# A change to a kernel

A Trainium2 kernel in raw Bass. Each change is traced through the code before it is run; then its result is given, and at the end why.

## The inputs

From the reference program:

~~~python
D_MODEL = 1024
BATCH = 1
SEQ = 512
DEPTH = 1
DEC_BATCH = 8
DEC_SEQ = 4
PAST_LEN = 2048
PAGE_SIZE = 128
N_META = 16
MLA_HEADS = 8
QK_NOPE = 64
QK_ROPE = 32
V_DIM = 64
Q_RANK = 256
KV_RANK = 128
ROPE_THETA = 10000.0
Q_BLOCK = 128
SM_SCALE = (QK_NOPE + QK_ROPE) ** -0.5
ML_HEADS = 4
ML_DH = 128
ML_W = ML_HEADS * ML_DH
CHUNK = 64
MLA_W = MLA_HEADS * V_DIM
MIX_W = MLA_W + ML_W
O_CQ = 0
O_CKV = O_CQ + Q_RANK
O_KR = O_CKV + KV_RANK
O_MQ = O_KR + QK_ROPE
O_MK = O_MQ + ML_W
O_MV = O_MK + ML_W
O_MO = O_MV + ML_W
O_G = O_MO + ML_W
IN_W = O_G + 2 * ML_HEADS
PEER_HEADS = 8
N_KEYS = 128
N_EXPERTS = N_KEYS * N_KEYS
PEER_DQ = 256
PEER_TOPK = 16
PEER_BLOCK = 256
DN_ALPHA = (2.0 * DEPTH) ** 0.25
DN_BETA = (8.0 * DEPTH) ** -0.25
EPS = 1e-5
kernel_name = "hymba_mla_mlstm_peer_step"
~~~

The reference program's inputs, by name, type and shape:

~~~text
x_prompt: float32 [1, 512, 1024]
x_sample: float32 [8, 4, 1024]
cache_ckv: float32 [1, 160, 128, 128]
cache_kpe: float32 [1, 160, 128, 32]
page_table: int32 [8, 16]
state_C: float32 [1, 8, 4, 128, 128]
state_n: float32 [1, 8, 4, 128]
state_m: float32 [1, 8, 4]
meta_tokens: float32 [16, 1024]
ln_in_g: float32 [1024]
ln_in_b: float32 [1024]
w_in: float32 [1, 1024, 2472]
b_gates: float32 [1, 8]
q_norm_g: float32 [1, 256]
w_qb: float32 [1, 256, 768]
kv_norm_g: float32 [1, 128]
w_kvb: float32 [1, 128, 1024]
mh_norm_g: float32 [1, 512]
w_o: float32 [1, 1024, 1024]
ln1_g: float32 [1, 1024]
ln1_b: float32 [1, 1024]
w_pq: float32 [1, 1024, 2048]
sub_keys: float32 [1, 8, 2, 128, 128]
expert_u: float32 [1, 16384, 1024]
expert_v: float32 [1, 16384, 1024]
ln2_g: float32 [1, 1024]
ln2_b: float32 [1, 1024]
~~~

## The kernel

This version passes the check below. Parts that the changes do not touch are left out, as marked.

~~~python
from contextlib import ExitStack
import concourse.bass as bass
from concourse import mybir
ALU = mybir.AluOpType
ACT = mybir.ActivationFunctionType
F32 = mybir.dt.float32
F32R = mybir.dt.float32r
I32 = mybir.dt.int32
U32 = mybir.dt.uint32
AX = mybir.AxisListType.X
D = 1024
KD = D // 128
NS = 32
SB, SS = 8, 4
NPR = 528
NT = NS + NPR
TR = 112
TI = NT // TR
HALF = NT // 2
NH, NOPE, ROPE, VD = 8, 64, 32, 64
MH, DH = 4, 128
QR, KVR = 256, 128
SM_SCALE = float((NOPE + ROPE) ** -0.5)
PAGES, PAGE = 16, 128
PH, NK, TOPK = 8, 128, 16
ALPHA = float(2.0 ** 0.25)
BIG = 1e30
EC = 32
ROUNDS = NK // EC
PT = (256, NT - 256)
T0 = (0, PT[0])
PM = max(PT)
PAIR = tuple(n // (EC // 2) for n in PT)
GTS = tuple((n - n // 2, n // 2) for n in PAIR)
GTM = max(map(max, GTS))
RECORD = KVR + PAGE + PAGE // 4
Z0W = QR + KVR + ROPE + 2 * MH
CONSTS = dict(ident=128, iota=128, ones=128, mask=TI * NT, ltd0=TR, ltdc=TR, lt01=TR, smask=SB * NS, sellast=128,
              lsel=NS, selb=SB, lastb=SB, pmask=1, cos=TI * 16, sin=TI * 16)
VECS = dict(qg=QR, kvg=KVR, mhg=MH * DH, bg=2 * MH, m0=TI * MH)
def offsets(table, at=0):
    out = {}
    for name, n in table.items():
        out[name] = (at, n)
        at += n
    return out, at
CO, C_END = offsets(CONSTS)
VO, V_END = offsets(VECS, C_END)
SMALL = V_END
XT0 = 5504
BODY = XT0 + KD * NT
def build(nc, x, consts, vecs, lnin, ln1, ln2, w_in, w_qb, w_uk, w_uv, w_o, w_pq, sub_keys,
          eu, ev, cache, pages, ct0, nt0,
          o_y, o_ckv, o_kpe, o_c, o_n, o_m, o_cs, o_ns):
    with ExitStack() as ctx:
        lo = ctx.enter_context(nc.sbuf_tensor("lo", [128, BODY], F32))
        ps = ctx.enter_context(nc.psum_tensor("ps", [128, 8, 512], F32))
        ptab = ctx.enter_context(nc.sbuf_tensor("ptab", [1, SB * PAGES], I32))
        def sem(name):
            return ctx.enter_context(nc.semaphore(name))
        ghr = ctx.enter_context(nc.sbuf_tensor("ghr", [TR, NK], F32R))
        mixer = ExitStack()
        hi = mixer.enter_context(nc.sbuf_tensor("hi", [128, 52900 - BODY], F32))
        mixer.close()
        def view(off, *dims, rows=128, r0=0):
            n = 1
            for d in dims:
                n *= d
            a = lo[r0:r0 + rows, off:off + n] if off < BODY else hi[r0:r0 + rows, off - BODY:off - BODY + n]
            if len(dims) == 1:
                return a
            if len(dims) == 2:
                return a.rearrange("p (a b) -> p a b", a=dims[0])
            if len(dims) == 3:
                return a.rearrange("p (a b c) -> p a b c", a=dims[0], b=dims[1])
            return a.rearrange("p (a b c d) -> p a b c d", a=dims[0], b=dims[1], c=dims[2])
        def const(name, *dims, rows=128):
            off, n = (CO | VO)[name]
            return view(off, *(dims or (n,)), rows=rows)
        ident, iota, ones = const("ident"), const("iota"), const("ones")
        mask = const("mask", TI, NT, rows=TR)
        smask = const("smask", SB, NS, rows=NS)
        cos, sin = const("cos", TI, 16, rows=TR), const("sin", TI, 16, rows=TR)
        small_at = [SMALL]
        def small(*dims, rows=TR):
            n = 1
            for d in dims:
                n *= d
            v = view(small_at[0], *dims, rows=rows)
            small_at[0] += n
            assert small_at[0] <= XT0
            return v
        st6 = small(MH, 6)
# ... lines 94 to 97 left out
        gat = small(TI, 2 * MH)
        gabs, glog = small(TI, MH), small(TI, MH)
        lf, cum, cs = small(TI, MH), small(TI, MH), small(TI, MH)
        mm, mabs, nm = small(TI, MH), small(TI, MH), small(TI, MH)
        emm, am = small(TI, MH), small(TI, MH)
        den, rden = small(MH), small(MH)
        mx1, nb, rsum, rrec = small(3, 1), small(3, 1), small(3, 1), small(3, 1)
        nml = small(MH, rows=128)
        wsp = small(TI, MH)
        nq = small(MH, SB, rows=NS)
        ssq = small(TI, 2)
        mx4 = small(MH)
        wss = small(MH, rows=NS)
        smx = small(4, rows=NS)
        nqs = small(MH, rows=NS)
        mlast = small(MH, rows=NS)
        hT = view(XT0, KD, NT)
        cs_bc = view(XT0, MH, NT)
        wexp = view(XT0 + MH * NT, MH, NT, rows=TR)
        H0 = BODY
        hid = view(H0, TI, D, rows=TR)
        LNV = H0 + TI * D
        lnv = view(LNV, 2, D, rows=TR)
        TT0 = LNV + 2 * D
        tt = view(TT0, 8, NT)
        MQ0 = TT0 + 8 * NT
        mqT = view(MQ0, MH, NT)
        Z0 = MQ0 + MH * NT
        z0 = view(Z0, TI, Z0W, rows=TR)
        ZK = Z0 + TI * Z0W
        zkvo = view(ZK, 3, TI, 512, rows=TR)
        zk, zv, zo = zkvo[:, 0], zkvo[:, 1], zkvo[:, 2]
        W0 = ZK + 3 * TI * 512
        wring = view(W0, 2, KD, 512)
        olT = view(W0, NH, NT)
        WQB = W0 + NH * NT
        wqb = view(WQB, 2, NH * (NOPE + ROPE))
        Q0 = W0 + 2 * KD * 512
        qnT = view(Q0, 4, NT)
        sbuf_s = [view(at, NT, rows=TR) for at in (Q0, Q0 + NT, WQB)]
        sbuf_pt = view(Q0 + 2 * NT, 2, NT, rows=TR)
        QRT = Q0 + 4 * NT
        qrT = view(QRT, 2, NT)
        QRK = QRT + 2 * NT
        qrk = view(QRK, TI, NH * ROPE, rows=TR)
        QL = QRK + TI * NH * ROPE
        qlT = view(QL, NH, NT)
        kp4 = view(QL, TI, 4, ROPE, rows=TR)
        junk = view(QL + 640, D, rows=TR)
        rtmp = view(QL + 1664, 4, TI * 16, rows=TR)
        WUK = 51876
        wuk, wuv = view(WUK, 4, 128), view(WUK + 512, NH * VD)
        ct = view(QL, MH * SB, DH)
        cach = [view(at, PAGES, RECORD) for at in (ZK, Q0, Q0 + PAGES * RECORD)]
        qs = view(LNV, SB, NH * SS)
        qrs4 = view(LNV + 256, SB, NH * SS)
# ... lines 154 to 158 left out
        rqt = view(LNV, 4, NH, 16, rows=TR)
        dg = view(XT0 + MH * NT, 2, MH, TR, rows=TR)
        vw = view(Q0, 2, MH * DH, rows=TR)
        cst = view(Q0 + 2 * NT, MH * DH + MH)
        sR = view(Q0 + 1700, MH, SB, rows=NS)
        aLb = view(Q0 + 1732, MH * SB)
        wsb = view(Q0 + 1764, MH, SB, rows=NS)
        s_p = view(XT0, PAGES * PAGE + NS, rows=NS)
        s_pt = view(XT0 + 2080, PAGES + 1, NS)
        s_mx = view(XT0 + 2080 + 544, 4, rows=NS)
        XM = Q0
        xm = view(XM, KD, NT)
        WO = MQ0
        wo = view(WO, KD, D)
        SK = XM + KD * NT
# ... lines 174 to 177 left out
        TK = MQ0
# ... lines 179 to 189 left out
        tsum = view(TK + 4608, PH, rows=TR)
        P0 = CO["mask"][0]
        pickT = view(P0, 4, NT)
        ab = view(P0 + 4 * NT, 2, PM)
        hraw = view(P0 + 4 * NT + 2 * PM, 2, PM)
        assert P0 + 4 * NT + 4 * PM <= SMALL
        def sb(name, dims, dt):
            return ctx.enter_context(nc.sbuf_tensor(name, [128] + dims, dt))
# ... lines 198 to 209 left out
        def as32(ap):
            return ap.bitcast(F32)
# ... lines 212 to 230 left out
        PIECES = ([(d, 0, PT[0], d // 2, PT[0] * (d % 2)) for d in range(KD)],
                  [(d, 0, w, d, 0) for d in range(5)] + [(5 + n, 0, rest, n, w) for n in range(3)]
                  + [(5 + n, rest, w - rest, 3 + n // 2, w + (w - rest) * (n % 2)) for n in range(3)])
        FIRST = [(i, i * TR // PAIR[0], min((i + 1) * TR // PAIR[0], EC // 2)) for i in range(3)]
        assert TR % PAIR[0] == 0
        NJ = TI * NH
        def tile(i):
            return slice(i * TR, (i + 1) * TR)
        def half(n):
            return slice(n * HALF, (n + 1) * HALF)
        def passes(n):
            return slice(T0[n], T0[n] + PT[n])
        def bc(ap, axis, n):
            return ap.unsqueeze(axis).broadcast_to(ap.shape[:axis] + [n] + ap.shape[axis:]) if isinstance(ap.shape, list) \
                else ap.unsqueeze(axis).broadcast_to(list(ap.shape[:axis]) + [n] + list(ap.shape[axis:]))
        block = ctx.enter_context(nc.Block())
        @block.sync
        def _(sp):
# ... lines 249 to 298 left out
            def expert_block(p, blk, n):
                if n is not None:
                    sp.wait_ge(s["ul_done"], n)
                sp.dma_start(uraw[p][:, :], eu[blk].rearrange("p k e -> p (k e)")).then_inc(u_in[p], 16)
                if n is not None:
                    sp.wait_ge(s["vl_done"], n)
                sp.dma_start(vraw[p][:, :], ev[blk]).then_inc(v_in[p], 16)
# ... lines 306 to 320 left out
            for i in range(TI):
                sp.wait_ge(s["ln_done"], 2 * TI + i + 1)
                sp.dma_start(o_y[tile(i), :], yt[:, i, :]).then_inc(s["out_y"], 16)
            sp.wait_ge(s["out_m"], 16)
            sp.wait_ge(s["out_y"], 16 * TI)
        @block.tensor
        def _(pe):
            pe.wait_ge(s["consts_in"], 32)
            def hidden_transposes(n):
                i = n % TI
                pe.wait_ge(s["ln_done"], n + 1)
                if n >= 2:
                    pe.wait_ge(s["ht_done"], n - 1)
                for k in range(KD):
                    last = nc.tensor.transpose(ps[:, 4 + 2 * (n % 2) + k // 4, (k % 4) * TR:(k % 4 + 1) * TR],
                                               hid[:, i, k * 128:(k + 1) * 128], ident[0:TR, 0:TR])
                last.then_inc(s["ht_ps"], 1)
# ... lines 338 to 423 left out
            def mla_scores(j):
                i, h = divmod(j, NH)
                if j >= 2:
                    pe.wait_ge(s["mla_max"], j - 1)
                o = 32 * (h % 4)
                nk = TR * (i + 1)
                for lo, hi in ((0, min(nk, 512)),) + (((512, nk),) if nk > 512 else ()):
                    out = ps[0:TR, 2 * (j % 2) + lo // 512, 0:hi - lo]
                    nc.tensor.matmul(out, qlT[:, h, tile(i)], tt[:, 0, lo:hi], start=True, stop=False)
                    last = nc.tensor.matmul(out, qrT[o:o + 32, h // 4, tile(i)], tt[o:o + 32, 1, lo:hi],
                                            start=False, stop=True, tile_position=(o, 0))
                last.then_inc(s["mla_s"], 1)
            def turn(src, i):
                for t in range(i + 1):
                    last = nc.tensor.transpose(ps[0:TR, 4 + t // 4, (t % 4) * TR:(t % 4 + 1) * TR], src[:, tile(t)],
                                               ident[0:TR, 0:TR])
                return last
            def mla_turn(j):
                pe.wait_ge(s["mla_p"], j + 1)
                if j >= 1:
                    pe.wait_ge(s["mla_pt"], j)
                turn(sbuf_s[j % 3], j // NH).then_inc(s["mla_tps"], 1)
            def mla_values(j):
                i = j // NH
                pe.wait_ge(s["mla_pt"], j + 1)
                if j >= 2:
                    pe.wait_ge(s["mla_done"], j - 1)
                for t in range(i + 1):
                    last = nc.tensor.matmul(ps[:, 6 + j % 2, 0:TR], z0[:, t, QR:QR + KVR], sbuf_pt[:, j % 2, tile(t)],
                                            start=(t == 0), stop=(t == i))
                last.then_inc(s["mla_o"], 1)
# ... lines 455 to 473 left out
            for h in range(MH):
                last = nc.tensor.transpose(ps[0:NS, 7, h * 128:(h + 1) * 128], numT[:, h, :], ident)
            last.then_inc(s["numi_ps"], 1)
            pe.wait_ge(s["inter_done"], 1)
            def ml_scores(n):
                i, h = divmod(n, MH)
                if n >= 2:
                    pe.wait_ge(s["ml_p"], n - 1)
                nk = TR * (i + 1)
                for lo, hi in ((0, min(nk, 512)),) + (((512, nk),) if nk > 512 else ()):
                    last = nc.tensor.matmul(ps[0:TR, 2 * (n % 2) + lo // 512, 0:hi - lo], mqT[:, h, tile(i)],
                                            tt[:, 4 + h, lo:hi], start=True, stop=True)
                last.then_inc(s["ml_qk"], 1)
            def ml_turn(n):
                i, h = divmod(n, MH)
                pe.wait_ge(s["ml_p"], n + 1)
                if n >= 1:
                    pe.wait_ge(s["ml_pt"], n)
                turn(wexp[:, h], i).then_inc(s["ml_tps"], 1)
            def ml_values(n):
                i, h = divmod(n, MH)
                pe.wait_ge(s["ml_pt"], n + 1)
                if i >= 1 and h == 0:
                    pe.wait_ge(s["ml_h"], i)
                for t in range(i + 1):
                    last = nc.tensor.matmul(ps[0:TR, 6, h * 128:(h + 1) * 128], sbuf_pt[:, n % 2, tile(t)],
                                            zv[:, t, h * 128:(h + 1) * 128], start=(t == 0), stop=(t == i))
                last.then_inc(s["ml_num"], 1)
            for i in range(TI):
                for h in range(MH + 2):
                    n = i * MH + h
                    if h < MH:
                        ml_scores(n)
                    if 1 <= h <= MH:
                        ml_turn(n - 1)
                    if h >= 2:
                        ml_values(n - 2)
            nc.tensor.matmul(ps[:, 7, 0:MH], const("sellast", rows=TR), mm[:, TI - 1, :], start=True, stop=True)
            nc.tensor.matmul(ps[0:NS, 7, 8:8 + MH], const("lsel", rows=NS), mm[0:NS, 0, :],
                             start=True, stop=True).then_inc(s["mlast_ps"], 1)
            pe.wait_ge(s["wsp_done"], 1)
            for i in range(TI):
                pe.wait_ge(s["vw_ready"], i + 1)
                for h in range(MH):
                    k = zk[:, i, h * 128:(h + 1) * 128]
                    nc.tensor.matmul(ps[:, 0, h * 128:(h + 1) * 128], k, vw[:, i % 2, h * 128:(h + 1) * 128],
                                     start=(i == 0 and h == 0), stop=(i == TI - 1), skip_group_check=True)
                    last = nc.tensor.matmul(ps[:, 1, h:h + 1], k, wsp[:, i, h:h + 1],
                                            start=(i == 0 and h == 0), stop=(i == TI - 1), skip_group_check=True)
                last.then_inc(s["cst_ps"], 1)
            pe.wait_ge(s["sel_ready"], 1)
            nc.tensor.matmul(ps[:, 7, 16:48], ones[0:NS, :], sR.rearrange("p h b -> p (h b)"),
                             start=True, stop=True).then_inc(s["sel_ps"], 1)
            pe.wait_ge(s["wsb_done"], 1)
            for h in range(MH):
# ... lines 529 to 618 left out
            def gates(p, g, n, n_free):
                pe.wait_ge(s["oh1_ready"], g)
                pe.wait_ge(s["oh2_ready"], g)
                if n_free is not None:
                    pe.wait_ge(s["g_done"], n_free)
                for t in range(GTS[n][p]):
                    last = nc.tensor.matmul(ps[:, 6 + t // 8, (t % 8) * 2 * EC:(t % 8 + 1) * 2 * EC], oh1[p][:, t, :],
                                            oh2[p][:, t].rearrange("p a e -> p (a e)"), start=True, stop=True)
                last.then_inc(s["g_ps"], 1)
            def up(p, n, n_u, n_free):
                pe.wait_ge(s["ul_done"], n_u)
                if n_free is not None:
                    pe.wait_ge(s["a_done"], n_free)
                for k in range(KD):
                    for a, b in ((uh, xh), (uh, xl), (ul, xh)):
                        last = nc.tensor.matmul(ps[:, 5, 0:PT[n]], a[p][:, k * 128:(k + 1) * 128], b[:, k, 0:PT[n]],
                                                start=(k == 0 and b is xh and a is uh), stop=(k == KD - 1 and a is ul))
                last.then_inc(s["s_ps"], 1)
            def down(p, n, n_h, first, last_block):
                pe.wait_ge(s["h_done"], n_h)
                pe.wait_ge(s["vl_done"], n_h)
                for a, b in ((vh, hh), (vh, hl), (vl, hh)):
                    for d, t0, m, bank, col in PIECES[n]:
                        last = nc.tensor.matmul(ps[:, bank, col:col + m], a[p][:, d * 128:(d + 1) * 128], b[p][:, t0:t0 + m],
                                                start=(first and col == 0 and a is vh and b is hh),
                                                stop=(last_block and a is vl), skip_group_check=True)
                last.then_inc(s["y_ps"], 1)
# ... lines 646 to 664 left out
                    def pair(j, first=False, last=False):
                        for p in range(2):
                            if r < 2 * ROUNDS - 1:
                                gates(p, j * 2 + (b0 + EC + p + 1), (r + 1) // ROUNDS, j * 2 + (b0 + EC + p))
                            if not (last and p == 1):
                                up(1 - p, n, j * 2 + (b0 + p + 2), j * 2 + (b0 + p + 1))
                            down(p, n, j * 2 + (b0 + p + 1), first and p == 0, last and p == 1)
# ... lines 672 to 687 left out
        def _(act):
            steps = [0]
            def step(ins):
                steps[0] += 1
                ins.then_inc(s["act_step"], 1)
                act.wait_ge(s["act_step"], steps[0])
            def copy(out, in_):
                return nc.scalar.activation(out, in_, ACT.Copy)
            def norm_roots(at):
                for i in range(TI):
                    act.wait_ge(s["var_ready"], at + i + 1)
                    nc.scalar.activation(rstd[:, i:i + 1], rs1, ACT.Sqrt).then_inc(s["std_ready"], 1)
                    if at < 2 * TI and i >= 1:
                        hidden_copies(at + i - 1)
                if at < 2 * TI:
                    hidden_copies(at + TI - 1)
            def hidden_copies(n):
                i = n % TI
                act.wait_ge(s["ht_ps"], n + 1)
                for a in range(2):
                    last = copy(hT[:, 4 * a:4 * a + 4, tile(i)],
                                ps[:, 4 + 2 * (n % 2) + a, 0:4 * TR].rearrange("p (k t) -> p k t", k=4))
                last.then_inc(s["ht_done"], 1)
# ... lines 711 to 728 left out
            for i in range(TI):
                act.wait_ge(s["tt_ps"], i + 1)
                for a in range(2):
                    last = copy(tt[:, 4 * a:4 * a + 4, tile(i)],
                                ps[:, 4 + 2 * (i % 2) + a, 0:4 * TR].rearrange("p (k t) -> p k t", k=4))
                last.then_inc(s["tt_done"], 1)
# ... lines 735 to 743 left out
            for i in range(TI):
                act.wait_ge(s["qrt_ps"], i + 1)
                copy(qrT[:, :, tile(i)], ps[:, 4 + i % 2, 0:2 * TR].rearrange("p (k t) -> p k t", k=2)).then_inc(s["qrt_done"], 1)
            act.wait_ge(s["ls_abs"], 1)
            step(nc.scalar.activation(glog, gabs, ACT.Exp, scale=-1.0))
            nc.scalar.activation(glog, glog, ACT.Ln, bias=1.0).then_inc(s["ls_log"], 1)
            for i in range(TI):
                act.wait_ge(s["dg_ps"], i + 1)
                copy(cs_bc[:, :, tile(i)], ps[:, 4 + i % 2, 0:MH * TR].rearrange("p (h t) -> p h t", h=MH))\
                    .then_inc(s["csbc_done"], 1)
            def pt_copy(i, par):
                n = min(i + 1, 4) * TR
                last = copy(sbuf_pt[:, par, 0:n], ps[0:TR, 4, 0:n])
                if i == 4:
                    last = copy(sbuf_pt[:, par, n:n + TR], ps[0:TR, 5, 0:TR])
                return last
            def mla_pt(j):
                act.wait_ge(s["mla_tps"], j + 1)
                if j >= 2:
                    act.wait_ge(s["mla_o"], j - 1)
                pt_copy(j // NH, j % 2).then_inc(s["mla_pt"], 1)
            for j in range(NJ + 2):
                if j < NJ:
                    act.wait_ge(s["mla_max"], j + 1)
                    nk = TR * (j // NH + 1)
                    nc.scalar.activation(sbuf_s[j % 3][:, 0:nk], sbuf_s[j % 3][:, 0:nk], ACT.Exp, bias=nb[:, j % 3],
                                         scale=SM_SCALE, accum_out=rsum[:, j % 3]).then_inc(s["mla_exp"], 1)
                if j >= 2:
                    mla_pt(j - 2)
            def ml_pt(n):
                act.wait_ge(s["ml_tps"], n + 1)
                if n >= 2:
                    act.wait_ge(s["ml_num"], n - 1)
                pt_copy(n // MH, n % 2).then_inc(s["ml_pt"], 1)
            for i in range(TI):
                nk = TR * (i + 1)
                act.wait_ge(s["ml_m"], i + 1)
                for h in range(MH):
                    nc.scalar.activation(wexp[:, h, 0:nk], wexp[:, h, 0:nk], ACT.Exp, bias=nm[:, i, h:h + 1]).then_inc(s["ml_w"], 1)
                nc.scalar.activation(emm[:, i, :], mabs[:, i, :], ACT.Exp, scale=-1.0)
                nc.scalar.activation(am[:, i, :], am[:, i, :], ACT.Exp).then_inc(s["ml_w"], 1)
                for h in range(MH):
                    ml_pt(i * MH + h)
                act.wait_ge(s["hvar"], i + 1)
                nc.scalar.activation(rs4, rs4, ACT.Sqrt).then_inc(s["hstd"], 1)
            act.wait_ge(s["ws_lin"], 1)
            nc.scalar.activation(wsp, wsp, ACT.Exp).then_inc(s["ws_exp"], 1)
            act.wait_ge(s["sws_lin"], 1)
            nc.scalar.activation(wss, wss, ACT.Exp).then_inc(s["sws_exp"], 1)
            for b in range(SB):
                act.wait_ge(s["sm_max"], b + 1)
                if b >= 1:
                    act.wait_ge(s["sm_tps"], b)
                step(nc.scalar.activation(s_p[:, 0:2048].rearrange("p (g q k) -> p q g k", g=PAGES, q=4),
                                          ps[0:NS, 0:4, :].rearrange("p q (g k) -> p q g k", g=PAGES), ACT.Exp,
                                          bias=smx[:, 2:3], scale=SM_SCALE, accum_out=smx[:, 0:1]))
                nc.scalar.activation(s_p[:, 2048:2080], s_p[:, 2048:2080], ACT.Exp, bias=smx[:, 2:3], scale=SM_SCALE,
                                     accum_out=smx[:, 1:2]).then_inc(s["sm_exp"], 1)
                act.wait_ge(s["sm_tps"], b + 1)
                if b >= 1:
# ... lines 804 to 806 left out
            for g in range(13):
# ... lines 808 to 810 left out
                else:
                    ins = copy(xm[:, 4:8, tile(g - 8)], ps[:, g % 4, 0:MH * TR].rearrange("p (h t) -> p h t", h=MH))
                ins.then_inc(s["xm_done"], 1)
            norm_roots(TI)
# ... lines 815 to 820 left out
            def gate_high(p, tok, r, n):
                m = GTS[r // ROUNDS][p]
                act.wait_ge(s["g_ps"], n)
                g = ps[:, 6:8, :].rearrange("p b c -> p (b c)")[:, 0:m * 2 * EC].rearrange("p (t a e) -> p t a e", t=m, a=2)
                copy(gm[r % 2][:, bass.ds(tok, m), :], g[:, :, 0]).then_inc(s["g_high"], 1)
            def high_part(dst, src, sem_in, n_in, free, n_free, done):
                act.wait_ge(sem_in, n_in)
                if n_free is not None:
                    act.wait_ge(free, n_free)
                copy(dst[:, :], src[:, :]).then_inc(done, 1)
            def gelu(p, n, n_s, n_free):
                act.wait_ge(s["s_ps"], n_s)
                if n_free is not None:
                    act.wait_ge(s["h_done"], n_free)
                nc.scalar.activation(ab[:, p, 0:PT[n]], ps[:, 5, 0:PT[n]], ACT.Gelu_apprx_tanh).then_inc(s["a_done"], 1)
# ... lines 836 to 840 left out
            for i in range(TI):
                act.wait_ge(s["tk_lin"], i + 1)
                nc.scalar.activation(cv, cv, ACT.Exp).then_inc(s["tk_exp"], 1)
                act.wait_ge(s["pk_ps"], i + 1)
                copy(pickT[:, :, tile(i)], ps[:, i % 2, 0:4 * TR].rearrange("p (k t) -> p k t", k=4)).then_inc(s["pk_done"], 1)
                if i < len(FIRST):
                    for g in range(2 * FIRST[i][1], 2 * FIRST[i][2]):
# ... lines 848 to 856 left out
                def next_gates(j, p):
                    m = (r + 1) // ROUNDS
                    if r < 2 * ROUNDS - 1:
                        gate_high(p, j * PAIR[m] + p * GTS[m][0], r + 1, j * 2 + (b0 + EC + p + 1))
                def block(j, p, n_free, last):
                    gelu(p, n, j * 2 + (b0 + p + 1), n_free)
                    if last < 2:
                        high_part(uh[p], uraw[p], u_in[p], j * 16 + (b0 * 8 + 32), s["s_ps"], j * 2 + (b0 + p + 1), s["uh_done"])
                    if last < 3:
                        high_part(vh[1 - p], vraw[1 - p], v_in[1 - p], j * 16 + (b0 * 8 + 16 + 16 * p), s["y_ps"],
                                  j * 2 + (b0 + p) if n_free is not None else None, s["vh_done"])
                    next_gates(j, p)
# ... lines 869 to 885 left out
            def first_keys(tok, n, g):
                if g > 1:
                    pool.wait_ge(s["oh1_ready"], g - 1)
                nc.gpsimd.tensor_copy(keys[0][:, 0:GTS[n][0]], pickT[:, 0, tok:tok + GTS[n][0]]).then_inc(s["keys_ready"], 1)
            def key_rows(p, n, tok, g, first=False, last=False):
                if not first:
                    pool.wait_ge(s["g_ps"], g + -2)
                if not (first and p == 0):
                    pool.wait_ge(s["oh1_ready"], g + -1)
                pool.wait_ge(s["keys_ready"], g)
                if not last:
                    m = GTS[n][1 - p]
                    nc.gpsimd.tensor_copy(keys[1 - p][:, 0:m], pickT[:, 0, bass.ds(tok, m)]).then_inc(s["keys_ready"], 1)
                for t in range(GTS[n][p]):
                    ins = nc.gpsimd.tensor_scalar(oh1[p][:, t, :], iota, keys[p][:, t:t + 1], None, ALU.is_equal)
                ins.then_inc(s["oh1_ready"], 1)
            def stretch(n, t0, g0, pairs):
                first_keys(t0, n, g0 + 1)
                a = GTS[n][0]
                if g0 == 0:
                    for p in range(2):
                        key_rows(p, n, (p + 1) * a, p + 1, first=True)
                with pool.Fori(int(g0 == 0), pairs - 1) as j:
                    for p in range(2):
                        key_rows(p, n, j * PAIR[n] + (t0 + (PAIR[n] if p else a)), j * 2 + (g0 + p + 1))
                for p in range(2):
                    key_rows(p, n, t0 + (pairs - 1) * PAIR[n] + a, g0 + 2 * pairs - 1 + p, last=(p == 1))
# ... lines 913 to 919 left out
        def _(dve):
            steps = [0]
            v = nc.vector
            def step(ins):
                steps[0] += 1
                ins.then_inc(s["dve_step"], 1)
                dve.wait_ge(s["dve_step"], steps[0])
            def layer_norm(row, i, n, g, b):
                for a in range(2):
                    ins = v.bn_stats(st6[:, a, :], row[:, a * 512:(a + 1) * 512])
                step(ins)
                step(v.bn_aggr(mv2, st6[:, 0:2, :]))
                v.tensor_scalar(rs1, mv2[:, 1:2], 1e-5, None, ALU.add).then_inc(s["var_ready"], 1)
                dve.wait_ge(s["std_ready"], n + 1)
                step(v.reciprocal(rstd[:, i:i + 1], rstd[:, i:i + 1]))
                step(v.tensor_scalar(row, row, mv2[:, 0:1], rstd[:, i:i + 1], ALU.subtract, ALU.mult))
                step(v.tensor_tensor(row, row, g, ALU.mult))
                v.tensor_tensor(row, row, b, ALU.add).then_inc(s["ln_done"], 1)
            dve.wait_ge(s["consts_in"], 32)
            dve.wait_ge(s["x_in"], 16)
# ... lines 940 to 947 left out
            v.tensor_scalar(ssq[:, :, 0], ssq[:, :, 0], 1.0 / KVR, 1e-6, ALU.mult, ALU.add)
            v.tensor_scalar(ssq[:, :, 1], ssq[:, :, 1], 1.0 / QR, 1e-6, ALU.mult, ALU.add).then_inc(s["ssq_ready"], 1)
            x1, x2 = z0[:, :, QR + KVR:QR + KVR + 16], z0[:, :, QR + KVR + 16:QR + KVR + 32]
            t4 = [rtmp[:, n].rearrange("p (i r) -> p i r", i=TI) for n in range(4)]
# ... lines 952 to 968 left out
            for i in range(TI):
# ... lines 970 to 976 left out
                v.tensor_tensor(a, rqt[:, 0], rqt[:, 1], ALU.subtract)
                ins = v.tensor_tensor(b, rqt[:, 2], rqt[:, 3], ALU.add)
                ins.then_inc(s["rot_done"], 1)
                dve.wait_ge(s["rot_done"], i + 1)
# ... lines 981 to 988 left out
            v.tensor_copy(qrs4.rearrange("p b (h t) -> p b h t", h=NH),
                          ps[:, 6, 0:256].rearrange("p (h b t) -> p b h t", h=NH, b=SB)).then_inc(s["qs_ready"], 1)
            step(v.tensor_tensor(gat, z0[:, :, QR + KVR + ROPE:Z0W], bc(const("bg", rows=TR), 1, TI), ALU.add))
            v.scalar_tensor_tensor(gabs, gat[:, :, MH:2 * MH], -1.0, gat[:, :, MH:2 * MH], ALU.mult, ALU.max).then_inc(s["ls_abs"], 1)
            step(v.tensor_scalar(lf, gat[:, :, MH:2 * MH], 0.0, None, ALU.min))
# ... lines 994 to 1004 left out
            def mla_max(j):
                nk = TR * (j // NH + 1)
                dve.wait_ge(s["mla_s"], j + 1)
                if j >= 3:
                    dve.wait_ge(s["mla_tps"], j - 2)
                src = ps[0:TR, 2 * (j % 2):2 * (j % 2) + 2, :].rearrange("p a b -> p (a b)")[:, 0:nk]
                step(v.tensor_tensor_reduce(sbuf_s[j % 3][:, 0:nk], src, mask[:, j // NH, 0:nk], 1.0, -3e38,
                                            ALU.add, ALU.max, mx1[:, j % 3]))
                v.tensor_scalar(nb[:, j % 3], mx1[:, j % 3], -SM_SCALE, None, ALU.mult).then_inc(s["mla_max"], 1)
            def mla_norm(j):
                nk = TR * (j // NH + 1)
                dve.wait_ge(s["mla_exp"], j + 1)
                step(v.reciprocal(rrec[:, j % 3], rsum[:, j % 3]))
                v.tensor_scalar(sbuf_s[j % 3][:, 0:nk], sbuf_s[j % 3][:, 0:nk], rrec[:, j % 3], None, ALU.mult)\
                    .then_inc(s["mla_p"], 1)
            def mla_copy(j):
                dve.wait_ge(s["mla_o"], j + 1)
                v.tensor_copy(olT[:, j % NH, tile(j // NH)], ps[:, 6 + j % 2, 0:TR]).then_inc(s["mla_done"], 1)
            dve.wait_ge(s["dg_ps"], TI)
            dve.wait_ge(s["z_done"], 28)
            for j in range(NJ + 4):
                if j < NJ:
                    mla_max(j)
                if 1 <= j <= NJ:
                    mla_norm(j - 1)
                if j >= 4:
                    mla_copy(j - 4)
            dve.wait_ge(s["inter_ps"], 1)
            v.tensor_copy(numT, ps[:, 6, 0:128].rearrange("p (h t) -> p h t", h=MH)).then_inc(s["numt_done"], 1)
            step(v.tensor_tensor(nq, ps[0:NS, 6, 256:288].rearrange("p (h b) -> p h b", h=MH),
                                 bc(const("selb", rows=NS), 1, MH), ALU.mult))
            step(v.tensor_reduce(nqs, nq, AX, ALU.add))
            dve.wait_ge(s["numi_ps"], 1)
            v.tensor_copy(numi, ps[0:NS, 7, :].rearrange("p (h v) -> p h v", h=MH)).then_inc(s["inter_done"], 1)
            dve.wait_ge(s["csbc_done"], TI)
            m0 = const("m0", TI, MH, rows=TR)
            for i in range(TI):
                nk = TR * (i + 1)
                if i >= 1:
                    dve.wait_ge(s["ml_tps"], MH * i)
                for h in range(MH):
                    ins = v.tensor_tensor_reduce(wexp[:, h, 0:nk], cs_bc[0:TR, h, 0:nk], mask[:, i, 0:nk], 1.0, -3e38,
                                                 ALU.add, ALU.max, mx4[:, h:h + 1])
                step(ins)
                step(v.tensor_tensor(mm[:, i, :], mx4, m0[:, i, :], ALU.max))
                v.tensor_scalar(nm[:, i, :], mm[:, i, :], -1.0, None, ALU.mult)
                v.tensor_tensor(mabs[:, i, :], cum[:, i, :], mm[:, i, :], ALU.add)
                v.tensor_tensor(am[:, i, :], m0[:, i, :], mm[:, i, :], ALU.subtract).then_inc(s["ml_m"], 1)
                for h in range(MH):
                    n = i * MH + h
                    dve.wait_ge(s["ml_w"], (MH + 1) * i + h + 1)
                    dve.wait_ge(s["ml_qk"], n + 1)
                    src = ps[0:TR, 2 * (n % 2):2 * (n % 2) + 2, :].rearrange("p a b -> p (a b)")[:, 0:nk]
                    v.tensor_tensor_reduce(wexp[:, h, 0:nk], src, wexp[:, h, 0:nk], 1.0, 0.0, ALU.mult, ALU.add,
                                           den[:, h:h + 1]).then_inc(s["ml_p"], 1)
                dve.wait_ge(s["ml_p"], MH * (i + 1))
                dve.wait_ge(s["ml_w"], (MH + 1) * (i + 1))
                if i == 0:
                    step(v.tensor_tensor(nqs, nqs, am[0:NS, 0, :], ALU.mult))
                    v.tensor_tensor(numi, numi, bc(am[0:NS, 0, :], 2, DH), ALU.mult)
                    step(v.tensor_tensor(den[0:NS], den[0:NS], nqs, ALU.add))
                step(v.scalar_tensor_tensor(den, den, -1.0, den, ALU.mult, ALU.max))
                step(v.tensor_tensor(den, den, emm[:, i, :], ALU.max))
                step(v.reciprocal(rden, den))
                dve.wait_ge(s["ml_num"], MH * (i + 1))
                num = ps[0:TR, 6, :].rearrange("p (h v) -> p h v", h=MH)
                if i == 0:
                    step(v.tensor_copy(hbuf, num))
                    step(v.tensor_tensor(hbuf[0:NS], hbuf[0:NS], numi, ALU.add))
                    num = hbuf
                v.tensor_tensor(hbuf, num, bc(rden, 2, DH), ALU.mult).then_inc(s["ml_h"], 1)
                dve.wait_ge(s["ml_h"], i + 1)
                for h in range(MH):
                    ins = v.bn_stats(st6[:, h, :], hbuf[:, h, :])
                step(ins)
                for h in range(MH):
                    ins = v.bn_aggr(mvh[:, h, :], st6[:, h:h + 1, :])
                step(ins)
                v.tensor_scalar(rs4, mvh[:, :, 1], 1e-5, None, ALU.add).then_inc(s["hvar"], 1)
                dve.wait_ge(s["hstd"], i + 1)
                step(v.reciprocal(rs4, rs4))
                for h in range(MH):
                    ins = v.tensor_scalar(hbuf[:, h, :], hbuf[:, h, :], mvh[:, h, 0:1], rs4[:, h:h + 1],
                                          ALU.subtract, ALU.mult)
# ... lines 1089 to 1119 left out
            step(v.tensor_tensor(nf, nf, aLb, ALU.mult))
            v.tensor_tensor(nf, nf, ps[:, 6, 0:32], ALU.add).then_inc(s["sst_done"], 1)
            def state_values(b):
                if b >= 2:
                    dve.wait_ge(s["sst_ps"], b)
                v.tensor_tensor(vw[0:NS, b % 2].rearrange("p (h v) -> p h v", h=MH),
                                zv[0:NS, 0, :].rearrange("p (h v) -> p h v", h=MH), bc(wsb[:, :, b], 2, DH), ALU.mult)\
                    .then_inc(s["vwb_ready"], 1)
            state_values(0)
            for b in range(SB):
# ... lines 1130 to 1132 left out
                for h in range(MH):
                    c = h * SB + b
                    ins = v.scalar_tensor_tensor(ct[:, c, :], ct[:, c, :], aLb[:, c:c + 1],
                                                 ps[:, 2 + b % 2, h * 128:(h + 1) * 128], ALU.mult, ALU.add)
                ins.then_inc(s["sst_done"], 1)
            dve.wait_ge(s["ml_tps"], TI * MH)
            def sm_max(b):
                dve.wait_ge(s["sm_s"], b + 1)
                if b >= 1:
                    dve.wait_ge(s["sm_tps"], b)
                v.tensor_reduce(smx[:, 0:1], ps[0:NS, 0:4, :].rearrange("p a b -> p (a b)"), AX, ALU.max)
                step(v.tensor_tensor_reduce(s_p[:, 2048:2080], ps[0:NS, 4, 0:NS], smask[:, b, :], 1.0, -3e38,
                                            ALU.add, ALU.max, smx[:, 1:2]))
                step(v.tensor_tensor(smx[:, 2:3], smx[:, 0:1], smx[:, 1:2], ALU.max))
                v.tensor_scalar(smx[:, 2:3], smx[:, 2:3], -SM_SCALE, None, ALU.mult).then_inc(s["sm_max"], 1)
# ... lines 1148 to 1188 left out
            def take_sums(n):
                dve.wait_ge(s["y_ps"], NK * (n + 1))
                for d, t0, m, bank, col in PIECES[n]:
                    seg = hT[:, d, T0[n] + t0:T0[n] + t0 + m]
                    ins = v.scalar_tensor_tensor(seg, seg, ALPHA, ps[:, bank, col:col + m], ALU.mult, ALU.add)
                ins.then_inc(s["y_done"], 1)
            def low_part(dst, src, high, done_high, n):
                dve.wait_ge(done_high, n)
                return v.tensor_tensor(dst[:, :], src[:, :], as32(high[:, :]), ALU.subtract)
            def gate_rows(p, tok, r, n, n_free):
                m = GTS[r // ROUNDS][p]
                if n_free is not None:
                    dve.wait_ge(s["g_ps"], n_free)
                e0 = (r % ROUNDS) * EC
                v.tensor_tensor(oheq[:, p, 0:m], bc(pickT[:, 1, bass.ds(tok, m)], 2, EC), bc(iota[:, e0:e0 + EC], 1, m),
                                ALU.is_equal).then_inc(s["e2_equal"], 1)
                dve.wait_ge(s["e2_equal"], n)
                for part in range(2):
                    ins = v.tensor_tensor(oh2[p][:, 0:m, part], oheq[:, p, 0:m], bc(pickT[:, 2 + part, bass.ds(tok, m)], 2, EC),
                                          ALU.mult)
                ins.then_inc(s["oh2_ready"], 1)
            def gate_sum(p, tok, r, n):
                m = GTS[r // ROUNDS][p]
                dve.wait_ge(s["g_high"], n)
                g = ps[:, 6:8, :].rearrange("p b c -> p (b c)")[:, 0:m * 2 * EC].rearrange("p (t a e) -> p t a e", t=m, a=2)
                dst = gm[r % 2][:, bass.ds(tok, m), :]
                v.tensor_tensor(dst, dst, g[:, :, 1], ALU.add).then_inc(s["g_done"], 1)
            def first_gates(i, k):
                if not 0 <= i < len(FIRST):
                    return
                _, a, b = FIRST[i]
                if k == 0:
                    dve.wait_ge(s["pk_done"], i + 1)
                g = 2 * a + k
                if 2 * a < g <= 2 * b:
                    gate_sum((g - 1) % 2, (g - 1) * GTS[0][0], 0, g)
                if g < 2 * b:
                    gate_rows(g % 2, g * GTS[0][0], 0, g + 1, g - 1 if g >= 2 else None)
# ... lines 1227 to 1270 left out
            def gate(p, e, r, n_a, n_free):
                dve.wait_ge(s["a_done"], n_a)
                if n_free is not None:
                    dve.wait_ge(s["y_ps"], n_free)
                w = slice(0, PT[r // ROUNDS])
                g = gm[r % 2][:, w, bass.ds(e, 1)].rearrange("p t a -> p (t a)")
                v.tensor_tensor(hh[p][:, w], ab[:, p, w], g, ALU.mult)
                v.tensor_tensor(hraw[:, p, w], ab[:, p, w], g, ALU.mult).then_inc(s["h_raw"], 1)
                dve.wait_ge(s["h_raw"], n_a)
                v.tensor_tensor(hl[p][:, w], hraw[:, p, w], as32(hh[p][:, w]), ALU.subtract).then_inc(s["h_done"], 1)
# ... lines 1281 to 1290 left out
                def block(j, p, n_free, last):
                    m = min((r + 1) // ROUNDS, 1)
                    tok = j * PAIR[m] + p * GTS[m][0]
                    if r < 2 * ROUNDS - 1:
                        gate_rows(p, tok + T0[m], r + 1, j * 2 + (b0 + EC + p + 1), j * 2 + (b0 + EC + p - 1))
                    gate(p, j * 2 + p, r, j * 2 + (b0 + p + 1), n_free)
                    if last < 2:
                        low_part(ul[p], uraw[p], uh[p], s["uh_done"], j * 2 + (b0 + p + 3)).then_inc(s["ul_done"], 1)
                    if r < 2 * ROUNDS - 1:
                        gate_sum(p, tok, r + 1, j * 2 + (b0 + EC + p + 1))
                    if last < 3:
                        low_part(vl[1 - p], vraw[1 - p], vh[1 - p], s["vh_done"], j * 2 + (b0 + p + 2)).then_inc(s["vl_done"], 1)
# ... lines 1303 to 1350 left out
def kernel(**inputs):
# ... lines 1352 to 1355 left out
    def rows(*vs):
        return np.ascontiguousarray(np.stack([np.broadcast_to(v.reshape(-1), (128, v.size)) for v in vs], 1))
    def tiles(w):
        return w.reshape(-1, 128, w.shape[1]).transpose(1, 0, 2)
# ... lines 1360 to 1382 left out
    ins = dict(
        x=x, consts=shape_constants(), vecs=vecs, lnin=rows(a["ln_in_g"], a["ln_in_b"]),
        ln1=rows(a["ln1_g"], a["ln1_b"]), ln2=rows(a["ln2_g"], a["ln2_b"]), w_in=w_in, w_qb=w_qb, w_uk=w_uk, w_uv=w_uv,
        w_o=tiles(a["w_o"][0]), w_pq=w_pq, sub_keys=sub_keys, eu=eu, ev=ev,
        cache=np.concatenate([ckv_c, ckv_c.transpose(0, 2, 1), kpe_c], axis=2),
        pages=a["page_table"].reshape(1, -1).astype(np.int32),
# ... lines 1389 to 1393 left out
    for name, v in ins.items():
        v = np.ascontiguousarray(v)
        arrays[name] = v
        args.append(nc.dram_tensor(name, v.shape, mybir.dt.from_np(v.dtype), kind="ExternalInput").ap())
    for name, shape in outs.items():
        args.append(nc.dram_tensor(name, shape, F32, kind="ExternalOutput").ap())
# ... lines 1400 to 1410 left out
~~~

## The check

Each version is built for the chip and then run in the instruction-level simulator with its race detector on. The run must end, and the outputs must be finite and agree with the reference within bounds. A version can fail by a data race, a semaphore race, a deadlock, NaN or inf, wrong values, a read of memory that it has not written, or a refusal by the build. The simulator fills memory that was never written with NaN and refuses most reads of bytes that still belong to an earlier tile. The race detector takes semaphore waits and drains, with what follows from them, as order. Queue order serves between TensorE's matmuls and transposes, except in the row-tile case below; on another engine it does not order a compute instruction's write after an earlier compute instruction's read, whatever the distance. It also counts as data races, when nothing orders them, two engines on one PSUM bank and 32-partition quadrant, reads included; two matmuls from different row tiles of one tiling mode into one bank and quadrant; and two Pool instructions in which different Q7 cores both read or both write the same 16 partitions, the cores being counted from each operand's start partition. A wait on an engine's compute instruction covers its earlier compute instructions. Most reads of SBUF or PSUM bytes last written under another tensor's name are refused, padding included.

## Change 1, to the kernel above

~~~diff
--- before.py
+++ after.py
@@ -113,7 +113,6 @@
         mlast = small(MH, rows=NS)
         hT = view(XT0, KD, NT)
         cs_bc = view(XT0, MH, NT)
-        wexp = view(XT0 + MH * NT, MH, NT, rows=TR)
         H0 = BODY
         hid = view(H0, TI, D, rows=TR)
         LNV = H0 + TI * D
@@ -132,6 +131,7 @@
         olT = view(W0, NH, NT)
         WQB = W0 + NH * NT
         wqb = view(WQB, 2, NH * (NOPE + ROPE))
+        wexp = [view(at, MH, NT, rows=TR) for at in (XT0 + MH * NT, WQB)]
         Q0 = W0 + 2 * KD * 512
         qnT = view(Q0, 4, NT)
         sbuf_s = [view(at, NT, rows=TR) for at in (Q0, Q0 + NT, WQB)]
@@ -489,25 +489,24 @@
                 pe.wait_ge(s["ml_p"], n + 1)
                 if n >= 1:
                     pe.wait_ge(s["ml_pt"], n)
-                turn(wexp[:, h], i).then_inc(s["ml_tps"], 1)
+                turn(wexp[i % 2][:, h], i).then_inc(s["ml_tps"], 1)
             def ml_values(n):
                 i, h = divmod(n, MH)
                 pe.wait_ge(s["ml_pt"], n + 1)
-                if i >= 1 and h == 0:
-                    pe.wait_ge(s["ml_h"], i)
+                if i >= 2 and h == 0:
+                    pe.wait_ge(s["ml_h"], i - 1)
                 for t in range(i + 1):
-                    last = nc.tensor.matmul(ps[0:TR, 6, h * 128:(h + 1) * 128], sbuf_pt[:, n % 2, tile(t)],
+                    last = nc.tensor.matmul(ps[0:TR, 6 + i % 2, h * 128:(h + 1) * 128], sbuf_pt[:, n % 2, tile(t)],
                                             zv[:, t, h * 128:(h + 1) * 128], start=(t == 0), stop=(t == i))
                 last.then_inc(s["ml_num"], 1)
-            for i in range(TI):
-                for h in range(MH + 2):
-                    n = i * MH + h
-                    if h < MH:
-                        ml_scores(n)
-                    if 1 <= h <= MH:
-                        ml_turn(n - 1)
-                    if h >= 2:
-                        ml_values(n - 2)
+            for n in range(TI * MH + 2):
+                if n < TI * MH:
+                    ml_scores(n)
+                if 1 <= n <= TI * MH:
+                    ml_turn(n - 1)
+                if n >= 2:
+                    ml_values(n - 2)
+            pe.wait_ge(s["ml_h"], TI - 1)
             nc.tensor.matmul(ps[:, 7, 0:MH], const("sellast", rows=TR), mm[:, TI - 1, :], start=True, stop=True)
             nc.tensor.matmul(ps[0:NS, 7, 8:8 + MH], const("lsel", rows=NS), mm[0:NS, 0, :],
                              start=True, stop=True).then_inc(s["mlast_ps"], 1)
@@ -775,13 +774,18 @@
                 if n >= 2:
                     act.wait_ge(s["ml_num"], n - 1)
                 pt_copy(n // MH, n % 2).then_inc(s["ml_pt"], 1)
-            for i in range(TI):
+            def ml_weights(i):
                 nk = TR * (i + 1)
                 act.wait_ge(s["ml_m"], i + 1)
                 for h in range(MH):
-                    nc.scalar.activation(wexp[:, h, 0:nk], wexp[:, h, 0:nk], ACT.Exp, bias=nm[:, i, h:h + 1]).then_inc(s["ml_w"], 1)
+                    w = wexp[i % 2][:, h, 0:nk]
+                    nc.scalar.activation(w, w, ACT.Exp, bias=nm[:, i, h:h + 1]).then_inc(s["ml_w"], 1)
                 nc.scalar.activation(emm[:, i, :], mabs[:, i, :], ACT.Exp, scale=-1.0)
                 nc.scalar.activation(am[:, i, :], am[:, i, :], ACT.Exp).then_inc(s["ml_w"], 1)
+            ml_weights(0)
+            for i in range(TI):
+                if i + 1 < TI:
+                    ml_weights(i + 1)
                 for h in range(MH):
                     ml_pt(i * MH + h)
                 act.wait_ge(s["hvar"], i + 1)
@@ -1038,25 +1042,30 @@
             v.tensor_copy(numi, ps[0:NS, 7, :].rearrange("p (h v) -> p h v", h=MH)).then_inc(s["inter_done"], 1)
             dve.wait_ge(s["csbc_done"], TI)
             m0 = const("m0", TI, MH, rows=TR)
-            for i in range(TI):
+            def ml_maxima(i):
                 nk = TR * (i + 1)
-                if i >= 1:
-                    dve.wait_ge(s["ml_tps"], MH * i)
+                if i >= 2:
+                    dve.wait_ge(s["ml_tps"], MH * (i - 1))
                 for h in range(MH):
-                    ins = v.tensor_tensor_reduce(wexp[:, h, 0:nk], cs_bc[0:TR, h, 0:nk], mask[:, i, 0:nk], 1.0, -3e38,
+                    ins = v.tensor_tensor_reduce(wexp[i % 2][:, h, 0:nk], cs_bc[0:TR, h, 0:nk], mask[:, i, 0:nk], 1.0, -3e38,
                                                  ALU.add, ALU.max, mx4[:, h:h + 1])
                 step(ins)
                 step(v.tensor_tensor(mm[:, i, :], mx4, m0[:, i, :], ALU.max))
                 v.tensor_scalar(nm[:, i, :], mm[:, i, :], -1.0, None, ALU.mult)
                 v.tensor_tensor(mabs[:, i, :], cum[:, i, :], mm[:, i, :], ALU.add)
                 v.tensor_tensor(am[:, i, :], m0[:, i, :], mm[:, i, :], ALU.subtract).then_inc(s["ml_m"], 1)
+            ml_maxima(0)
+            for i in range(TI):
+                nk = TR * (i + 1)
+                if i + 1 < TI:
+                    ml_maxima(i + 1)
                 for h in range(MH):
                     n = i * MH + h
                     dve.wait_ge(s["ml_w"], (MH + 1) * i + h + 1)
                     dve.wait_ge(s["ml_qk"], n + 1)
                     src = ps[0:TR, 2 * (n % 2):2 * (n % 2) + 2, :].rearrange("p a b -> p (a b)")[:, 0:nk]
-                    v.tensor_tensor_reduce(wexp[:, h, 0:nk], src, wexp[:, h, 0:nk], 1.0, 0.0, ALU.mult, ALU.add,
-                                           den[:, h:h + 1]).then_inc(s["ml_p"], 1)
+                    w = wexp[i % 2][:, h, 0:nk]
+                    v.tensor_tensor_reduce(w, src, w, 1.0, 0.0, ALU.mult, ALU.add, den[:, h:h + 1]).then_inc(s["ml_p"], 1)
                 dve.wait_ge(s["ml_p"], MH * (i + 1))
                 dve.wait_ge(s["ml_w"], (MH + 1) * (i + 1))
                 if i == 0:
@@ -1067,7 +1076,7 @@
                 step(v.tensor_tensor(den, den, emm[:, i, :], ALU.max))
                 step(v.reciprocal(rden, den))
                 dve.wait_ge(s["ml_num"], MH * (i + 1))
-                num = ps[0:TR, 6, :].rearrange("p (h v) -> p h v", h=MH)
+                num = ps[0:TR, 6 + i % 2, :].rearrange("p (h v) -> p h v", h=MH)
                 if i == 0:
                     step(v.tensor_copy(hbuf, num))
                     step(v.tensor_tensor(hbuf[0:NS], hbuf[0:NS], numi, ALU.add))
~~~

### Trace

1. The diff, hunk by hunk.
   - Views: the single `wexp` at XT0 + MH*NT becomes a list of two. The second is at WQB, each [TR, MH, NT] F32.
   - PE `ml_turn`: the source becomes `wexp[i % 2][:, h]`.
   - PE `ml_values`: the output bank becomes 6 + i % 2. The `ml_h` wait becomes i - 1, from i = 2.
   - PE loop: five loops of MH + 2 trips become one loop of TI*MH + 2 = 22 trips. `pe.wait_ge(s["ml_h"], TI - 1)` is added before the `sellast` matmul into bank 7.
   - ACT: `ml_weights(i)` is split out. Tile 0 is issued first, then tile i + 1 before the `ml_pt` calls of tile i.
   - DVE: `ml_maxima(i)` is split out. Tile i + 1 is issued before the `ml_p` operations of tile i, with its `ml_tps` wait at MH*(i - 1) from i = 2.
   - DVE: the `ml_p` operation uses `wexp[i % 2]`, and `num` is read from bank 6 + i % 2.

2. Addresses in words. BODY = 5504 + 4480 = 9984. H0 = 9984, LNV = 15104, TT0 = 17152, MQ0 = 21632, Z0 = 23872, ZK = 23872 + 2120 = 25992, W0 = 25992 + 7680 = 33672. WQB = 33672 + 4480 = 38152 and Q0 = 33672 + 8192 = 41864. `wexp[0]` covers 7744 to 9984 and ends exactly at BODY, so it stays in `lo`. `wexp[1]` covers 38152 to 40392, in `hi` and below Q0. No tensor grows.

3. Does `wexp[1]` overwrite live data? `olT` ends at 38152, where `wexp[1]` begins. `cach[0]` is 25992 to 30600 and `cach[1]` starts at 41864. `sbuf_s[2]` is 38152 to 38712, last used by j = 38. `mla_copy(39)` waits `mla_o` at 40. That wait covers earlier TensorE instructions, the turn of j = 38 included, and the turn itself followed the Exp and the scaling. The weight uses of `wring` and `wqb` lie before the MLA part on PE, so the same wait covers them. The views in the omitted lines after `qrs4`, probably `hbuf`, `numT` and `numi` among them, have no printed addresses. Nothing more can be said about them.

4. Banks. Bank 7 holds the `numi` transposes. DVE copies them and raises `inter_done`, which PE awaits before `ml_scores(0)`. Values of tiles 1 and 3 go to bank 7, those of 0, 2 and 4 to bank 6. For tile 2 the wait is `ml_h` >= 1: tile 0 has been taken out of bank 6 by then. For tile 4 it is `ml_h` >= 3, and tile 2 has been taken. The `sellast` matmul writes bank 7 after `ml_h` >= 4, when tile 3 has been read. DVE reading one bank while PE writes the other is no collision by the Trainium skill's PSUM page. The bank reuse closes.

5. Reuse of `wexp` and of the statistics. `ml_maxima(2)` overwrites tile 0's weights after `ml_tps` >= 4, that is after turns 0 to 3. `ml_maxima(4)` waits for 12, turns 0 to 11. `mx4` is shared, but `step(v.tensor_tensor(mm[:, i, :], mx4, ...))` awaits its reader's completion before the next maxima. `nm`, `mabs`, `am` and `emm` are indexed by tile. `ml_w` rises by 5 a tile in ACT order, so DVE's thresholds 5i + h + 1 still name the right activation. These close.

6. Start of the pipeline. DVE: `ml_maxima(0)` raises `ml_m` to 1, `ml_maxima(1)` raises it to 2 with no `ml_tps` wait. ACT: `ml_weights(0)` takes `ml_w` to 5, and `ml_weights(1)` takes it to 10. Then come `ml_pt(0)` to `ml_pt(3)`, each waiting for its turn. No cycle so far.

7. PE trips by hand.
   - n = 0: `ml_scores(0)`, `ml_qk` = 1.
   - n = 1: `ml_scores(1)`, then `ml_turn(0)` needs `ml_p` >= 1. DVE supplies it.
   - n = 2: `ml_scores(2)` needs `ml_p` >= 1. `ml_turn(1)` needs `ml_p` >= 2 and `ml_pt` >= 1. `ml_values(0)` gives `ml_num` = 1.
   - n = 3: scores 3, turn 2, values 1, `ml_num` = 2.
   - n = 4: `ml_scores(4)` needs `ml_p` >= 3. `ml_turn(3)` needs `ml_p` >= 4 and `ml_pt` >= 3. `ml_values(2)` gives `ml_num` = 3.
   - n = 5: `ml_scores(5)` needs `ml_p` >= 4, met. Next is `ml_turn(4)`, whose first instruction is `pe.wait_ge(s["ml_p"], n + 1)`, so `ml_p` >= 5. Only after it stands `ml_values(3)`, which would make `ml_num` = 4.

8. Can DVE supply the fifth `ml_p` at that point? In its trip i = 0 the h loop issues the operations for n = 0 to 3, so `ml_p` = 4. Then come the waits for `ml_p` 4 and `ml_w` 5, the `den` operations and the reciprocal. After them stands the unchanged `dve.wait_ge(s["ml_num"], MH * (i + 1))`, which is `ml_num` >= 4. The operation for n = 4 belongs to trip i = 1, behind that wait. Only `ml_maxima(1)` was moved ahead of it, and it does not increment `ml_p`.

9. Could `ml_num` reach 4 otherwise? Its printed increment is the one at the end of `ml_values`, one per call. Calls 0, 1 and 2 give 3, and the fourth sits behind PE's wait. Could `ml_p` reach 5 otherwise? Its printed increment is the DVE operation alone. Each engine's waits stand in its own instruction stream, and nothing lets PE pass its semaphore wait to reach the matmuls of `ml_values(3)`.
   The old loop ended each tile with h = 4 (turn 3, values 2) and h = 5 (values 3) before the next tile's first turn, so it had no such dependence.

10. State of ACT at that moment. `ml_pt(3)` waits `ml_tps` >= 4, met by `ml_turn(3)`, and `ml_num` >= 2, met. Then ACT waits `hvar` >= 1, which DVE raises only after passing its `ml_num` wait. So ACT blocks as well and cannot break the cycle.

11. The same pattern would recur at n = 9, 13 and 17, but the first boundary already stops everything. The later parts, including the bank 7 wait before `sellast`, are never reached.

12. Weighing. PE waits for `ml_p` = 5 before values 3, and DVE waits for `ml_num` = 4 before `ml_p` 5. This two-engine cycle holds on every schedule. The second `wexp`, the bank alternation and the shared statistics show no printed fault. An overlap with an omitted view near WQB remains only a possibility. The forecast is that the run stops at the boundary between tiles 0 and 1 of the mLSTM loop, with PE, DVE and ACT all waiting.

Verdict before the run: it deadlocks (chance of passing: 2 in 100).

### Result

The version deadlocked.

~~~text
DeadlockException: Deadlock detected!
simulate(): machine quiescent with 37 timeline(s) still parked — deadlock:
  core 0 I-2311: parked on SemWait { wait: SyncWait { sync_type: semaphore, id: 153, ant_name: Some("ml_p"), wait_mode: sem_ge_imm, wait_value: Some(5), wait_reg: None }, receive_overhead_ns: 12 }
  core 0 I-6203: parked on SemWait { wait: SyncWait { sync_type: semaphore, id: 158, ant_name: Some("hvar"), wait_mode: sem_ge_imm, wait_value: Some(1), wait_reg: None }, receive_overhead_ns: 8 }
  core 0 I-7120: parked on SemWait { wait: SyncWait { sync_type: semaphore, id: 204, ant_name: Some("pk_done"), wait_mode: sem_ge_imm, wait_value: Some(1), wait_reg: None }, receive_overhead_ns: 35 }
[cut]
~~~

## Trying a fix

Steps 7 to 10 found this fault. `ml_p` at 5 is PE's wait in `ml_turn(4)`, and `hvar` at 1 is ACT's. PE must issue `ml_values(3)` before that turn, so that DVE gets its fourth `ml_num`. The `pk_done` wait lies downstream; the rest is cut.

~~~diff
--- before.py
+++ after.py
@@ -503,8 +503,8 @@
                 if n < TI * MH:
                     ml_scores(n)
+                if n >= 2:
+                    ml_values(n - 2)
                 if 1 <= n <= TI * MH:
                     ml_turn(n - 1)
-                if n >= 2:
-                    ml_values(n - 2)
             pe.wait_ge(s["ml_h"], TI - 1)
             nc.tensor.matmul(ps[:, 7, 0:MH], const("sellast", rows=TR), mm[:, TI - 1, :], start=True, stop=True)
~~~

At n = 5 `ml_values(3)` needs `ml_pt` at 4, fed by turn 3 of n = 4, so `ml_num` reaches 4 before the wait for `ml_p` at 5. The boundaries at 9, 13 and 17 close alike. Every wait stays attached to its call, so bank and buffer reuse keep their order. The remaining risk is an unprinted view overlapping `wexp[1]`, or an ordering in left-out lines that the deadlock hid; both look small. Chance of passing: 87 in 100.

The patched version passed the check.

The pass confirms that values before turn breaks the cycle, and it shows no second fault in the simulator; the patched version was not run on a chip. The patch cures the fault and keeps both `wexp` buffers, the bank alternation and the lookahead. It gives up issuing the turn ahead of the value matmuls on the trips inside a tile, where the old order was harmless. "PE must issue" holds only while DVE's order stays as it is.

## Why change 1 failed

The deciding rule comes from the code: each engine meets its waits in stream order. PE's fourth `ml_num` stands behind its wait for `ml_p` at 5, and DVE's fifth `ml_p` stands behind its wait for `ml_num` at 4. The old per-tile loop was protected because its h = 5 trip ran the tile's last values before the next tile's first turn.

A chip would hang too (not run): the Trainium skill's page "Debugging Trainium Hangs" names unsatisfiable semaphore waits as a cause of hangs.

The trace in hindsight. Steps 7 to 9 decided it, and they hold; so does step 10 for ACT. In step 3, the statement that the weight uses of `wring` and `wqb` lie before the MLA part on PE rests on left-out lines, as does any overlap with the unprinted views, which it left open. The deadlock alone does not settle these; that the patched version passes, with the same second `wexp` and the same alternating banks, shows that neither brings a fault in the simulator.

To carry over. When per-tile software-pipeline loops are flattened into one, walk the first trip across a tile boundary: check that nothing the consumer needs to finish the old tile is issued behind a wait that only the consumer's next tile can meet.
